# Zero-filling of the expert output buffer in DRAM during the dense FFN phase, with the matching completion counts

A Trainium2 kernel in raw Bass, reviewed for correctness before it was run.

## The reference

~~~python
import jax, jax.numpy as jnp
from jax import lax
import numpy as np
D_MODEL = 1024
BATCH = 1
SEQ = 512
DEPTH = 2
N_MIXERS = 2
N_HEADS = 8
QK_NOPE_DIM = 128
QK_ROPE_DIM = 64
V_HEAD_DIM = 128
Q_LORA_RANK = 512
KV_LORA_RANK = 256
ROPE_THETA = 10000.0
Q_BLOCK = 128
POOL_WINDOWS = (2, 4, 8, 16)
N_POOL_GROUPS = len(POOL_WINDOWS)
POOL_GROUP_DIM = D_MODEL // N_POOL_GROUPS
D_FF_DENSE = 2688
N_EXPERTS = 8
TOP_K = 2
D_FF_EXPERT = 1344
MOE_BLOCK = 256
RMS_EPS = 1e-6
N_MLA_LAYERS = (DEPTH + 1) // 2
N_POOL_LAYERS = DEPTH // 2
kernel_name = "hybrid_mla_pool_moe_decoder"
def rms_norm(x, g):
    xf = x.astype(jnp.float32)
    y = xf * lax.rsqrt(jnp.mean(xf * xf, axis=-1, keepdims=True) + RMS_EPS)
    return (y * g.astype(jnp.float32)).astype(x.dtype)
def rope_tables(positions):
    inv_freq = ROPE_THETA ** (-jnp.arange(0, QK_ROPE_DIM, 2, dtype=jnp.float32) / QK_ROPE_DIM)
    ang = positions.astype(jnp.float32)[..., None] * inv_freq
    return jnp.cos(ang), jnp.sin(ang)
def apply_rope(x, cos, sin):
    xf = x.astype(jnp.float32)
    x1, x2 = jnp.split(xf, 2, axis=-1)
    return jnp.concatenate([x1 * cos - x2 * sin, x2 * cos + x1 * sin], axis=-1).astype(x.dtype)
def mla(h, cos, sin, w_down, q_norm, w_uq, kv_norm, w_ukv, w_o):
    B, S, _ = h.shape
    down = h @ w_down
    c_q, c_kv, k_rope = jnp.split(down, [Q_LORA_RANK, Q_LORA_RANK + KV_LORA_RANK], axis=-1)
    q = (rms_norm(c_q, q_norm) @ w_uq).reshape(B, S, N_HEADS, QK_NOPE_DIM + QK_ROPE_DIM)
    q_nope, q_rope = q[..., :QK_NOPE_DIM], q[..., QK_NOPE_DIM:]
    q_rope = apply_rope(q_rope, cos[:, :, None, :], sin[:, :, None, :])
    k_rope = apply_rope(k_rope, cos, sin)
    kv = (rms_norm(c_kv, kv_norm) @ w_ukv).reshape(B, S, N_HEADS, QK_NOPE_DIM + V_HEAD_DIM)
    k_nope, v = kv[..., :QK_NOPE_DIM], kv[..., QK_NOPE_DIM:]
    scale = (QK_NOPE_DIM + QK_ROPE_DIM) ** -0.5
    q_nope = q_nope * scale
    q_rope = q_rope * scale
    outs = []
    for i in range(S // Q_BLOCK):
        q0, q1 = i * Q_BLOCK, (i + 1) * Q_BLOCK
        s = (jnp.einsum('bqhd,bkhd->bhqk', q_nope[:, q0:q1], k_nope[:, :q1])
             + jnp.einsum('bqhr,bkr->bhqk', q_rope[:, q0:q1], k_rope[:, :q1]))
        mask = jnp.arange(q0, q1)[:, None] >= jnp.arange(q1)[None, :]
        s = jnp.where(mask, s.astype(jnp.float32), -jnp.inf)
        p = jax.nn.softmax(s, axis=-1).astype(v.dtype)
        outs.append(jnp.einsum('bhqk,bkhd->bqhd', p, v[:, :q1]))
    o = jnp.concatenate(outs, axis=1).reshape(B, S, N_HEADS * V_HEAD_DIM)
    return o @ w_o
def multiscale_pool(h, pool_w, pool_scale):
    B, S, D = h.shape
    hf = h.astype(jnp.float32)
    t = jnp.arange(1, S + 1, dtype=jnp.float32)
    groups = []
    for g, w in enumerate(POOL_WINDOWS):
        hg = hf[..., g * POOL_GROUP_DIM:(g + 1) * POOL_GROUP_DIM]
        cs = jnp.cumsum(hg, axis=1)
        cs_lag = jnp.pad(cs[:, :S - w], ((0, 0), (w, 0), (0, 0)))
        cnt = jnp.minimum(t, float(w))[None, :, None]
        groups.append((cs - cs_lag) / cnt - hg)
    z = jnp.stack(groups, axis=2).astype(h.dtype)
    y = jnp.einsum('bsgc,gcd->bsgd', z, pool_w).reshape(B, S, D)
    return y * pool_scale
def swiglu(h, w_gate, w_up, w_down):
    return (jax.nn.silu(h @ w_gate) * (h @ w_up)) @ w_down
def moe_swiglu(h, router, w_gate, w_up, w_down):
    B, S, D = h.shape
    N = B * S
    NK = N * TOP_K
    xf = h.reshape(N, D)
    logits = (xf @ router).astype(jnp.float32)
    top_v, top_i = lax.top_k(logits, TOP_K)
    gates = jax.nn.softmax(top_v, axis=-1)
    flat_e = top_i.reshape(-1).astype(jnp.int32)
    flat_tok = jnp.arange(NK, dtype=jnp.int32) // TOP_K
    flat_g = gates.reshape(-1)
    order = jnp.argsort(flat_e)
    sorted_e = flat_e[order]
    counts = jnp.bincount(flat_e, length=N_EXPERTS).astype(jnp.int32)
    padded = (counts + MOE_BLOCK - 1) // MOE_BLOCK * MOE_BLOCK
    pad_end = jnp.cumsum(padded)
    pad_start = pad_end - padded
    start = jnp.cumsum(counts) - counts
    rank = jnp.arange(NK, dtype=jnp.int32) - start[sorted_e]
    dest = pad_start[sorted_e] + rank
    n_blocks = -(-NK // MOE_BLOCK) + N_EXPERTS
    P = n_blocks * MOE_BLOCK
    buf_tok = jnp.zeros((P,), jnp.int32).at[dest].set(flat_tok[order])
    buf_gate = jnp.zeros((P,), jnp.float32).at[dest].set(flat_g[order])
    block_e = jnp.clip(jnp.searchsorted(pad_end, jnp.arange(n_blocks, dtype=jnp.int32) * MOE_BLOCK,
                                        side='right'), 0, N_EXPERTS - 1).astype(jnp.int32)
    xb = xf[buf_tok].reshape(n_blocks, MOE_BLOCK, D)
    def expert_block(args):
        xblk, e = args
        return swiglu(xblk, w_gate[e], w_up[e], w_down[e])
    yb = lax.map(expert_block, (xb, block_e)).reshape(P, D)
    y = jnp.zeros((N, D), h.dtype).at[buf_tok].add(yb * buf_gate[:, None].astype(yb.dtype))
    return y.reshape(B, S, D)
def setup_inputs(seed: int = 0) -> dict:
    key = jax.random.key(seed)
    ks = iter(jax.random.split(key, 32))
    def w(shape, fan_in):
        return jax.random.normal(next(ks), shape, jnp.float32) * (fan_in ** -0.5)
    def gain(shape):
        return 1.0 + 0.05 * jax.random.normal(next(ks), shape, jnp.float32)
    LA, LB = N_MLA_LAYERS, N_POOL_LAYERS
    x = jax.random.normal(next(ks), (BATCH, SEQ, D_MODEL), jnp.float32)
    positions = (jnp.arange(SEQ, dtype=jnp.int32)[None, :]
                 + jax.random.randint(next(ks), (BATCH, 1), 0, 1024, dtype=jnp.int32))
    return {
        "x": x,
        "positions": positions,
        "attn_norm": gain((DEPTH, D_MODEL)),
        "ffn_norm": gain((DEPTH, D_MODEL)),
        "mla_w_down": w((LA, D_MODEL, Q_LORA_RANK + KV_LORA_RANK + QK_ROPE_DIM), D_MODEL),
        "mla_q_norm": gain((LA, Q_LORA_RANK)),
        "mla_w_uq": w((LA, Q_LORA_RANK, N_HEADS * (QK_NOPE_DIM + QK_ROPE_DIM)), Q_LORA_RANK),
        "mla_kv_norm": gain((LA, KV_LORA_RANK)),
        "mla_w_ukv": w((LA, KV_LORA_RANK, N_HEADS * (QK_NOPE_DIM + V_HEAD_DIM)), KV_LORA_RANK),
        "mla_w_o": w((LA, N_HEADS * V_HEAD_DIM, D_MODEL), N_HEADS * V_HEAD_DIM),
        "pool_w": w((LB, N_POOL_GROUPS, POOL_GROUP_DIM, POOL_GROUP_DIM), POOL_GROUP_DIM),
        "pool_scale": gain((LB, D_MODEL)),
        "ffn_w_gate": w((LA, D_MODEL, D_FF_DENSE), D_MODEL),
        "ffn_w_up": w((LA, D_MODEL, D_FF_DENSE), D_MODEL),
        "ffn_w_down": w((LA, D_FF_DENSE, D_MODEL), D_FF_DENSE),
        "moe_router": w((LB, D_MODEL, N_EXPERTS), D_MODEL),
        "moe_w_gate": w((LB, N_EXPERTS, D_MODEL, D_FF_EXPERT), D_MODEL),
        "moe_w_up": w((LB, N_EXPERTS, D_MODEL, D_FF_EXPERT), D_MODEL),
        "moe_w_down": w((LB, N_EXPERTS, D_FF_EXPERT, D_MODEL), D_FF_EXPERT),
        "final_norm": gain((D_MODEL,)),
    }
def reference(x, positions, attn_norm, ffn_norm, mla_w_down, mla_q_norm, mla_w_uq, mla_kv_norm,
              mla_w_ukv, mla_w_o, pool_w, pool_scale, ffn_w_gate, ffn_w_up, ffn_w_down,
              moe_router, moe_w_gate, moe_w_up, moe_w_down, final_norm):
    h = x
    cos, sin = rope_tables(positions)
    for layer in range(DEPTH):
        a = layer // 2
        hn = rms_norm(h, attn_norm[layer])
        if layer % N_MIXERS == 0:
            h = h + mla(hn, cos, sin, mla_w_down[a], mla_q_norm[a], mla_w_uq[a], mla_kv_norm[a],
                        mla_w_ukv[a], mla_w_o[a])
        else:
            h = h + multiscale_pool(hn, pool_w[a], pool_scale[a])
        hn = rms_norm(h, ffn_norm[layer])
        if layer % 2 == 0:
            h = h + swiglu(hn, ffn_w_gate[a], ffn_w_up[a], ffn_w_down[a])
        else:
            h = h + moe_swiglu(hn, moe_router[a], moe_w_gate[a], moe_w_up[a], moe_w_down[a])
    return rms_norm(h, final_norm)
_drawn_inputs = setup_inputs
def setup_inputs(seed=0):
    import zlib
    import numpy as np
    out = dict(_drawn_inputs(seed))
    spreads = {}
    factors = {'mla_q_norm': 2.741}
    for name, (base, spread) in spreads.items():
        noise = np.random.default_rng([zlib.crc32(name.encode()), seed]).standard_normal(out[name].shape)
        drawn = base * np.exp(spread * noise) if base else spread * noise
        out[name] = __import__('jax').numpy.asarray(drawn.astype(out[name].dtype))
    for name, factor in factors.items():
        out[name] = (out[name] * factor).astype(out[name].dtype)
    return out
~~~

## The kernel before

This version passed the check below.

Parts that the change does not touch are left out, as marked.

~~~python
from contextlib import ExitStack
import concourse.bass as bass
import numpy as np
from concourse import mybir
F32 = mybir.dt.float32
F32R = mybir.dt.float32r
BF16 = mybir.dt.bfloat16
I32 = mybir.dt.int32
ACT = mybir.ActivationFunctionType
ALU = mybir.AluOpType
AX = mybir.AxisListType
P = 128
D = 1024
S = 512
T = S // P
KD = D // P
H = 8
NOPE = 128
ROPE = 64
VD = 128
QR = 512
KVR = 256
DOWN = QR + KVR + ROPE
FF = 2688
FT = FF // P
FG = 3
FI = FT // FG
E = 8
FE = 1344
FEF = FE // P
FTAIL = FE - FEF * P
WINDOWS = (2, 4, 8, 16)
WMAX = max(WINDOWS)
GD = D // len(WINDOWS)
EPS = 1e-6
SCALE = (NOPE + ROPE) ** -0.5
NEG = -1e30
THETA = 10000.0
C = 144
CH = C // 2
NARROW = 128
JMAX = E + 2 * S // (C + 1) + 1
NJ = JMAX + 1
XZERO = -(-(JMAX + 2) * C // (FI * FG))
XROWS = FI * FG * XZERO
YPIECES = 2 * (FI - 2)
YZERO = -(-(JMAX - E) * C // YPIECES)
ZP = CH
MACTS = FEF + 1
AHEAD = 8
JUNITS = 3 * FEF + 2
NCOL = (512, 512, FE - 1024)
NU = 18
RAWS = 9
HIS = 6
GU_END = (4, 8, 14)
GU_AT = (0, 4, 10)
DN_AT = (8, 14, 16)
ROUND = 1.5 * 2.0 ** 23
TWO_PI = (6.28125, 0.00193500518798828125, 2 * np.pi - 6.28125 - 0.00193500518798828125)
PI_IN = 3.1415925
UNIT = 1024
SLOTS = 8
STAGES = 8
STAGES_OWN = 6
class plan_weights:
    def __init__(self):
# ... lines 68 to 76 left out
        add("wo", (4, 5, 6, 7, 2, 3, 0, 1), (0, 1, 2, 3, 4, 5, 0, 1))
        for _ in range(FI):
            add("ffn", (2, 3, 0, 1, 2, 3, 4, 5, 6), (2, 3, 4, 5, 0, 1, 2, 3, 4))
        add("pool", (7, 0), (5, 0))
# ... lines 81 to 113 left out
def trunk(nc, a, out):
    plan = plan_weights()
    with ExitStack() as ctx:
        base = {}
        def sb(name, shape, dt=F32):
            t = ctx.enter_context(nc.sbuf_tensor(name, shape, dt))
# ... lines 120 to 123 left out
        def sem(name):
            return ctx.enter_context(nc.semaphore(name))
        bank = [ctx.enter_context(nc.psum_tensor(f"bank{b}", [P, 512], F32)) for b in range(8)]
# ... lines 127 to 185 left out
        ckvT_hi, ckvT_lo = (m[:, 4 * S:6 * S].rearrange("p (k s) -> p k s", k=2) for m in (act_hi_mem, act_lo_mem))
        f_hi, f_lo = (m[:, 0:FG * S].rearrange("p (k s) -> p k s", k=FG) for m in (act_hi_mem, act_lo_mem))
        def view(at, n, k=None):
            v = scratch[:, at:at + n]
            return v if k is None else v.rearrange("p (k n) -> p k n", k=k)
        xn = view(0, T * D, T)
        zero_rows = scratch[:, 0:D]
        cn = view(5120, 1792, 2)
        krope_tmp = view(6912, 128, 2)
# ... lines 195 to 241 left out
        xbuf = nc.dram_tensor("xbuf", (XROWS, D), F32, kind="Internal").ap()
        ybuf = nc.dram_tensor("ybuf", (JMAX * C, D), F32, kind="Internal").ap()
# ... lines 244 to 253 left out
        xg_landed = sem("xg_landed")
        zero_stored = sem("zero_stored")
        zeros_ready = sem("zeros_ready")
        scattered = sem("scattered")
# ... lines 258 to 373 left out
        def _(sp):
# ... lines 375 to 413 left out
            for t in range(T):
                sp.dma_start(h[:, t, :], a["x"][0, t * P:(t + 1) * P, :]).then_inc(x_again[t], 16)
            with sp.Fori(0, FI) as i:
                for j in range(FG):
                    for q, w in enumerate((f_gate, f_up)):
                        load("ffn", 2 * j + q, lambda st: [(cols(st, 8, P), w[:, :, bass.ds(i * (FG * P) + j * P, P)])], i)
                for j in range(FG):
                    load("ffn", 2 * FG + j,
                         lambda st: [(st, a["ffn_w_down"][0, bass.ds(i * (FG * P) + j * P, P), :])], i)
            for j in range(2):
                load("pool", j, lambda st: [(cols(st, 4, GD), pool_w[:, 4 * j:4 * j + 4, :])])
# ... lines 425 to 456 left out
            expert_job(before_last, final=True)
            def unit(u, e, n):
                at = u % NU
                if 6 <= u < RAWS:
                    sp.wait_ge(n_y_left, 1)
                sp.wait_ge(n_used, n * NU + (u + 1))
                raw, sem_ = u_raw[u % RAWS], n_landed[u % RAWS]
                for f in range(3):
                    w = NCOL[f]
                    if GU_AT[f] <= at < GU_END[f]:
                        k = 2 * (at - GU_AT[f])
                        for q, m in enumerate((m_gate, m_up)):
                            sp.dma_start(raw[:, 2 * w * q:2 * w * q + 2 * w].rearrange("p (k n) -> p k n", k=2),
                                         m[bass.ds(e, 1), :, k:k + 2, 512 * f:512 * f + w].rearrange("o p k n -> p (o k) n")
                                         ).then_inc(sem_, 16)
                    elif at == NU - 1 and f == 2:
                        sp.dma_start(raw[0:FTAIL, 0:D], m_down[bass.ds(e, 1), FEF * P:FE, :].rearrange("o p n -> p (o n)")
                                     ).then_inc(sem_, 16)
                    elif DN_AT[f] <= at < DN_AT[f] + 2:
                        row = 512 * f + 256 * (at - DN_AT[f])
                        for c in (1, 0):
                            sp.dma_start(raw[:, c * D:(c + 1) * D],
                                         m_down[bass.ds(e, 1), row + c * P:row + (c + 1) * P, :].rearrange("o p n -> p (o n)")
                                         ).then_inc(sem_, 16)
            sp.wait_ge(mix_done, T)
            narrow = sp.value_load(table[0:1, NJ + 2:NJ + 3], min_val=1, max_val=JMAX)
            e_first = sp.value_load(table[0:1, bass.ds(before_last + 2, 1)], min_val=0, max_val=E - 1)
            for u in range(5):
                unit(u, e_first, 0)
            with sp.Fori(0, narrow) as n:
                job = job_of(n + before_last + 1)
                e = sp.value_load(table[0:1, bass.ds(job + 1, 1)], min_val=0, max_val=E - 1)
                e_next = sp.value_load(table[0:1, bass.ds(job + 2, 1)], min_val=0, max_val=E - 1)
                for u in range(5, NU + 5):
                    unit(u, e if u < NU else e_next, n)
            sp.wait_ge(out_stored, 16 * T)
        @block.gpsimd
        def _(pool):
            steps = [0]
            def link(ins):
                steps[0] += 1
                ins.then_inc(pool_step, 1)
                pool.wait_ge(pool_step, steps[0])
            g = nc.gpsimd
            g.memset(eps_t[:, :], EPS).then_inc(eps_ready, 1)
            g.memset(ident[:, :], 0.0)
            link(g.memset(ident_b[:, :], 0.0))
            for m in (ident, ident_b):
                last = g.affine_select(out=m[:, :], in_=m[:, :], compare_op=ALU.not_equal, fill=1.0, base=0,
                                       pattern=[[-1, P]], channel_multiplier=1)
            last.then_inc(consts_ready, 1)
            g.memset(causal[:, :], 0.0)
            g.memset(zeros[:, :], 0.0)
            g.memset(ones_b[:, :], 1.0)
            link(g.memset(before_b[:, :], 1.0))
            g.affine_select(out=causal[:, :], in_=causal[:, :], compare_op=ALU.is_ge, fill=NEG, base=0,
                            pattern=[[-1, P]], channel_multiplier=1)
            g.affine_select(out=before_b[:, :], in_=before_b[:, :], compare_op=ALU.is_ge, fill=0.0, base=-1,
                            pattern=[[1, P]], channel_multiplier=-1).then_inc(consts_ready, 1)
            pool.dma_start(gain_c[:, 0:QR], a["mla_q_norm"].partition_broadcast(P).rearrange("p o d -> p (o d)")
                           ).then_inc(gainc_landed, 16)
            pool.dma_start(gain_c[:, QR:], a["mla_kv_norm"].partition_broadcast(P).rearrange("p o d -> p (o d)")
                           ).then_inc(gainc_landed, 16)
            pool.dma_start(router[:, :, :], a["moe_router"][0].rearrange("(k p) e -> p k e", p=P),
                           allow_slow_non_contiguous=True).then_inc(router_landed, 16)
            g.iota(iota_e[:, :], [[1, E]], base=0, channel_multiplier=0, allow_small_or_imprecise_dtypes=True
                   ).then_inc(iotas_ready, 1)
            g.iota(iota_j[:, :], [[1, NJ]], base=0, channel_multiplier=0, allow_small_or_imprecise_dtypes=True
                   ).then_inc(iotas_ready, 1)
            for n, w in enumerate(WINDOWS):
                g.memset(band[:, n, :], 1.0 / w)
                g.iota(band0[:, n, :], [[1, WMAX]], base=1, channel_multiplier=0, allow_small_or_imprecise_dtypes=True
                       ).then_inc(pool_step, 1)
                steps[0] += 1
            pool.wait_ge(pool_step, steps[0])
            for n, w in enumerate(WINDOWS):
                g.tensor_scalar(band0[:, n, :], band0[:, n, :], float(w), None, ALU.min).then_inc(counts_ready, 1)
            pool.wait_ge(counts_inv, 1)
            for n, w in enumerate(WINDOWS):
                for m, width in ((band, P + WMAX), (band0, WMAX)):
                    link(g.affine_select(out=m[:, n, :], in_=m[:, n, :], compare_op=ALU.is_ge, fill=0.0, base=0,
                                         pattern=[[1, width]], channel_multiplier=-1))
                    link(g.affine_select(out=m[:, n, :], in_=m[:, n, :], compare_op=ALU.is_ge, fill=0.0, base=w - 1,
                                         pattern=[[-1, width]], channel_multiplier=1))
                link(g.tensor_tensor(band[:, n, 0:P], band[:, n, 0:P], ident[:, :], ALU.subtract))
                link(g.tensor_tensor(band0[:, n, :], band0[:, n, :], ident[:, 0:WMAX], ALU.subtract))
            pool.sem_inc(consts_ready, 1)
            pool.wait_ge(pv_done, H)
            pool.wait_ge(pT_dve, H)
            pool.wait_ge(xn_ready, T)
            g.iota(iota_c, [[1, C]], base=0, channel_multiplier=0, allow_small_or_imprecise_dtypes=True
                   ).then_inc(iotas_ready, 1)
            link(g.tensor_copy(band_first, band[:, :, :]))
            g.tensor_copy(band_first[:, :, 0:WMAX], band0[:, :, :]).then_inc(consts_ready, 1)
            pool.dma_start(gain, gains["ffn0"].partition_broadcast(P).rearrange("p o d -> p (o d)")).then_inc(gain_landed, 16)
            pool.wait_ge(xn_ready, 2 * T)
            pool.dma_start(gain, gains["attn1"].partition_broadcast(P).rearrange("p o d -> p (o d)")).then_inc(gain_landed, 16)
            pool.dma_start(pscale, a["pool_scale"].partition_broadcast(P).rearrange("p o d -> p (o d)")
                           ).then_inc(pscale_landed, 16)
            pool.wait_ge(xnT_done, 2 * T)
            g.memset(zero_rows, 0.0).then_inc(zeros_ready, 1)
            pool.wait_ge(zeros_ready, 1)
            for i in range(FI):
                for j in range(FG):
                    if j == 0:
                        pool.wait_ge(prod_ready, i * FG + 2)
                    elif j == 2 and i < FI - 1:
                        pool.wait_ge(h_ffn, i * 8 + 4)
                    at = (i * FG + j) * XZERO
                    pool.dma_start(xbuf[at:at + XZERO, :], zero_rows[0:XZERO, :]).then_inc(zero_stored, 16)
                for n in range(2 * i, min(2 * i + 2, YPIECES)):
                    at = JMAX * C - (n + 1) * YZERO
                    pool.dma_start(ybuf[at:at + YZERO, :], zero_rows[0:YZERO, :]).then_inc(zero_stored, 16)
            pool.wait_ge(xn_ready, 3 * T)
            pool.dma_start(gain, gains["ffn1"].partition_broadcast(P).rearrange("p o d -> p (o d)")).then_inc(gain_landed, 16)
            pool.wait_ge(placed, 1)
            pool.wait_ge(zero_stored, 16 * (FI * FG + YPIECES))
            for c in range(2 * T):
                pool.indirect_dma_start(out=xbuf, out_offset=bass.IndirectOffsetOnAxis(ap=dest[:, c:c + 1], axis=0),
                                        in_=xn[:, c % T, :], in_offset=None).then_inc(scattered, 16)
            pool.wait_ge(scattered, 16 * 2 * T)
            pool.sem_inc(yn_free, 1)
            pool.wait_ge(xT_done, 1)
            pool.dma_start(xg, xbuf[C:2 * C, :].rearrange("(k p) n -> p k n", p=CH)).then_inc(xg_landed, 16)
            pool.wait_ge(routed, 1)
            before_last = pool.value_load(table[0:1, NJ + 3:NJ + 4], min_val=1, max_val=JMAX - 1)
            with pool.Fori(0, before_last) as job:
                pool.wait_ge(xT_done, job + 2)
                pool.dma_start(xg, xbuf[bass.ds(job * C + 2 * C, C), :].rearrange("(k p) n -> p k n", p=CH)
                               ).then_inc(xg_landed, 16)
                pool.wait_ge(y_ready, job + 2)
                pool.wait_ge(y_ready_dve, job + 2)
                pool.dma_start(ybuf[bass.ds(job * C, C), :].rearrange("(k p) n -> p k n", p=CH), yn
                               ).then_inc(y_stored, 16)
                pool.wait_ge(xg_landed, job * 16 + 32)
                pool.wait_ge(y_stored, job * 16 + 16)
                pool.sem_inc(yn_free, 1)
            pool.wait_ge(xT_done, before_last + 2)
            pool.dma_start(n_x, xbuf[bass.ds(before_last * C + 2 * C, P), :]).then_inc(n_x_landed, 16)
            pool.wait_ge(n_y_left, 1)
            pool.wait_ge(n_y_right, 1)
            pool.dma_start(ybuf[bass.ds(before_last * C, C), :].rearrange("(k p) n -> p k n", p=CH), yn
                           ).then_inc(y_stored, 16)
            pool.wait_ge(y_stored, before_last * 16 + 16)
            pool.sem_inc(n_y_free, 1)
            narrow = pool.value_load(table[0:1, NJ + 2:NJ + 3], min_val=1, max_val=JMAX)
            with pool.Fori(0, narrow) as n:
                pool.wait_ge(n_x_turned, n + 1)
                job = job_of(n + before_last + 1)
                pool.dma_start(n_x, xbuf[bass.ds(job * C + 2 * C, P), :]).then_inc(n_x_landed, 16)
                pool.wait_ge(n_y_left, n + 2)
                pool.wait_ge(n_y_right, n + 2)
                pool.dma_start(ybuf[bass.ds(job * C, P), :], n_y[:, :]).then_inc(n_y_stored, 16)
                pool.wait_ge(n_x_landed, n * 16 + 32)
                pool.wait_ge(n_y_stored, n * 16 + 16)
                pool.sem_inc(n_y_free, 1)
            for t in range(T):
                for k in range(2):
                    pool.indirect_dma_start(out=y_in[:, 2 * t + k, :], out_offset=None, in_=ybuf,
                                            in_offset=bass.IndirectOffsetOnAxis(ap=dest[:, k * T + t:k * T + t + 1], axis=0)
                                            ).then_inc(y_gathered[2 * t + k], 16)
        @block.scalar
        def _(act):
            s = nc.scalar
            steps = [0]
            def link(ins):
                steps[0] += 1
                ins.then_inc(act_step, 1)
                act.wait_ge(act_step, steps[0])
            def split(name, j, i=0, job=0, n=UNIT, parts=P):
                st, sl = plan.stage(name, j), plan.slot(name, j, i)
                act.wait_ge(landed[st], plan.landed(name, j, i, job))
                s.copy(w_hi[0:parts, sl, 0:n], stage(st)[0:parts, 0:n]).then_inc(weight_hi, 1)
            def norm_std(q, t):
                link(s.activation(xn[:, t, :], h[:, t, :], ACT.Square, scale=D ** -0.5, accum_out=sumsq[:, q:q + 1]))
                s.activation(rms[:, q:q + 1], sumsq[:, q:q + 1], ACT.Sqrt, bias=eps_t[:, 0:1]).then_inc(std_ready, 1)
            def norm_hi(q, t, banks=(0, 1)):
                act.wait_ge(xnT_done, q + 1)
                for b in range(2):
                    last = s.copy(hnT_hi[:, 4 * b:4 * b + 4, t * P:(t + 1) * P],
                                  bank[banks[b]][:, :].rearrange("p (k n) -> p k n", k=4))
                last.then_inc(xnT_hi, 1)
            act.dma_start(posi[:, :], a["positions"].rearrange("o (t p) -> p (o t)", p=P),
                          allow_slow_non_contiguous=True).then_inc(pos_landed, 16)
            act.dma_start(freq, a["rope_freq"].partition_broadcast(P).rearrange("p o d -> p (o d)")
                          ).then_inc(freq_landed, 16)
            act.wait_ge(eps_ready, 1)
            s.activation(warm[:, 0:1], eps_t[:, 0:1], ACT.Sqrt)
            def x_std(t):
                act.wait_ge(x_landed[t], 16)
                norm_std(t, t)
            def c_std_of(t):
                if t < T - 1:
                    act.wait_ge(c_done, t + 1)
                else:
                    act.wait_ge(down_freed, KD)
                b = 4 + 2 * (t % 2)
                s.activation(cn[:, t % 2, 0:QR], bank[b][:, :], ACT.Square, scale=QR ** -0.5, accum_out=sumsq[:, 16 + t:17 + t])
                link(s.activation(cn[:, t % 2, QR:QR + KVR], bank[b + 1][:, 0:KVR], ACT.Square, scale=KVR ** -0.5,
                                  accum_out=sumsq[:, 20 + t:21 + t]))
                s.activation(rms[:, 16 + t:17 + t], sumsq[:, 16 + t:17 + t], ACT.Sqrt, bias=eps_t[:, 0:1])
                s.activation(rms[:, 20 + t:21 + t], sumsq[:, 20 + t:21 + t], ACT.Sqrt, bias=eps_t[:, 0:1]).then_inc(c_std, 1)
            def c_hi(t):
                act.wait_ge(cT_done, t + 1)
                tok = slice(t * P, (t + 1) * P)
                s.copy(cqT_hi[:, :, tok], bank[2][:, :].rearrange("p (k n) -> p k n", k=4))
                s.copy(kr_hi[:, tok], bank[3][:, 2 * P:3 * P])
                s.copy(ckvT_hi[:, :, tok], bank[3][:, 0:2 * P].rearrange("p (k n) -> p k n", k=2)).then_inc(cT_hi, 1)
            x_std(0)
            for k in range(2):
                split("down", k, n=DOWN)
            norm_hi(0, 0)
            for k in range(2, 4):
                split("down", k, n=DOWN)
            x_std(1)
            for k in range(4, 8):
                split("down", k, n=DOWN)
            norm_hi(1, 1)
            x_std(2)
            x_std(3)
            act.wait_ge(trig_ready, 1)
            s.activation(sin_t[:, :, 32:64], trig_arg[:, 0], ACT.Sin)
            s.activation(cos_t[:, :, 0:32], trig_arg[:, 1], ACT.Sin)
            s.activation(cos_t[:, :, 32:64], trig_arg[:, 1], ACT.Sin)
            s.activation(sin_t[:, :, 0:32], trig_arg[:, 2], ACT.Sin).then_inc(trig_done, 1)
            c_std_of(0)
            norm_hi(2, 2)
# ... lines 684 to 692 left out
                act.wait_ge(q_done, 2 * pair + (hd + 1))
                s.mul(qn_hi[:, hd, :], bank[4][:, :], SCALE).then_inc(q_hi, 1)
            def k_out(pair, hd):
                act.wait_ge(k_done, 2 * pair + (hd + 1))
                s.copy(kn_hi[:, hd, :], bank[5][:, :]).then_inc(k_hi, 1)
            def q2_out(pair, hd):
                act.wait_ge(q2_done, 2 * pair + (hd + 1))
                s.copy(q2[:, hd, :], bank[4][:, :]).then_inc(q2_ready, 1)
            def rope_q_hi(t):
                act.wait_ge(rope_turned, t + 1)
                s.mul(rotated[t][:, :, 0, :], turned[t % 2].rearrange("p (h n) -> p h n", h=H), SCALE).then_inc(rope_hi, 1)
            c_hi(2)
            c_std_of(3)
            split("pair", 1)
            rope_q_hi(0)
            c_hi(3)
            for t in range(1, T):
                rope_q_hi(t)
            q_out(0, 0)
            k_out(0, 0)
            q2_out(0, 0)
            act.wait_ge(rope_done, T)
            for j in range(2):
                split("pair", j, 1)
            q_out(0, 1)
            k_out(0, 1)
            q2_out(0, 1)
            def attention(pair, more, between):
                def exps(hd):
                    for qb in range(T):
                        n = (qb + 1) * P
                        at = qb * (qb + 1) // 2 * P
                        col = 4 * hd + qb
                        act.wait_ge(max_ready, pair * 8 + col + 1)
                        s.activation(probs[:, hd, at:at + n], bank[qb][:, 0:n], ACT.Exp, bias=neg_max[:, col:col + 1],
                                     accum_out=row_sum[:, col:col + 1]).then_inc(exp_ready, 1)
                def turned(hd):
                    act.wait_ge(pT_done, pair * 2 + hd + 1)
                    s.copy(probsT[:, 0:512], bank[0][:, :])
                    s.copy(probsT[:, 896:1280], bank[2][:, 0:384]).then_inc(pT_act, 1)
                def head_out(hd):
                    act.wait_ge(pv_done, pair * 2 + hd + 1)
                    s.copy(oT_hi[:, bass.ds(pair * 2 + hd, 1), :], bank[3][:, :].unsqueeze(1)).then_inc(o_hi, 1)
                exps(0)
                between(0)
                if more:
                    q_out(pair + 1, 0)
                turned(0)
                if more:
                    k_out(pair + 1, 0)
                    q2_out(pair + 1, 0)
                head_out(0)
                exps(1)
                between(1)
                if more:
                    q_out(pair + 1, 1)
                turned(1)
                if more:
                    k_out(pair + 1, 1)
                    q2_out(pair + 1, 1)
                between(2)
                head_out(1)
                between(3)
            def next_pair(pair):
                def between(place):
                    if 1 <= place <= 2:
                        act.wait_ge(q_done, pair * 2 + 2)
                        act.wait_ge(k_done, pair * 2 + 2)
                        split("pair", place - 1, pair + 2)
                return between
            for pair in range(H // 2 - 2):
                attention(pair, True, next_pair(pair))
            attention(H // 2 - 2, True, lambda place: [split("wo", k) for k in ((0,), (1, 2), (3,), (4, 5))[place]])
            act.wait_ge(k_done, H)
            attention(H // 2 - 1, False, lambda place: [split("wo", k) for k in ((6,), (7,), (), ())[place]])
            def ffn_split(j):
                act.wait_ge(wo_freed, 5 + j)
                split("ffn", j)
            for t in range(T):
                if t == T - 1:
                    ffn_split(0)
                    norm_hi(T + 2, 2)
                    ffn_split(1)
                act.wait_ge(h_attn, t + 1)
                norm_std(T + t, t)
                if 0 < t < T - 1:
                    norm_hi(T + t - 1, t - 1)
            norm_hi(2 * T - 1, T - 1, banks=(2, 3))
            ffn_split(2)
            ffn_split(3)
            def ffn_act(i, j):
                act.wait_ge(gu_done, i * FG + j + 1)
                s.activation(f_silu[:, j % 2, :], bank[2 * (j % 2)][:, :], ACT.Silu).then_inc(silu_ready, 1)
                act.wait_ge(prod_ready, i * FG + j + 1)
                s.copy(f_hi[:, j, :], f_act[:, j % 2, :]).then_inc(act_hi, 1)
            def ffn(i, following):
                ffn_act(i, 0)
                for j in range(4, 9):
                    split("ffn", j, i)
                ffn_act(i, 1)
                ffn_act(i, 2)
                following()
            with act.Fori(0, FI - 1) as i:
                ffn(i, lambda: [split("ffn", j, i + 1) for j in range(4)])
            def last_splits():
                s.activation(warm[:, 0:1], eps_t[:, 0:1], ACT.Sqrt)
                for j in range(2):
                    act.wait_ge(pool_scaled, j + 1)
                    split("pool", j)
            ffn(FI - 1, last_splits)
            act.wait_ge(zero_stored, 16 * (FI * FG + YPIECES))
            for t in range(T):
                act.wait_ge(h_ffn, 8 * (FI - 1) + 4 + t + 1)
                norm_std(2 * T + t, t)
            for d in range(KD):
                act.wait_ge(z_done, d + 1)
                s.copy(zT_hi[:, d, :], bank[d][:, :]).then_inc(z_hi, 1)
            def rows_T(t):
                act.wait_ge(xnT_done, 2 * T + t + 1)
                s.copy(xnT[t % 2][:, 0:4, :], bank[6][:, :].rearrange("p (k n) -> p k n", k=4)).then_inc(xnT_hi, 1)
            for t in range(T):
                act.wait_ge(h_mix, t + 1)
                norm_std(3 * T + t, t)
                if t == 2:
                    rows_T(0)
            for t in range(1, T):
                rows_T(t)
            act.wait_ge(chosen, 1)
            s.activation(gate1[:, :], gate1[:, :], ACT.Exp).then_inc(exp_gate, 1)
            act.wait_ge(routed, 1)
            act.sem_inc(y_ready, 1)
            before_last = act.value_load(table[0:1, NJ + 3:NJ + 4], min_val=1, max_val=JMAX - 1)
            def unit_hi(u, n):
                rows, size = n_size(u)
                act.wait_ge(n_landed[u % RAWS], n_landings(u, n))
                act.wait_ge(n_used, n * NU + (u + RAWS - HIS + 1))
                s.copy(u_hi[u % HIS][0:rows, 0:size], u_raw[u % RAWS][0:rows, 0:size]).then_inc(n_hi, 1)
            def expert_job(job, final=False):
                used = job * JUNITS + AHEAD
                def silu(par, count):
                    act.wait_ge(expert_used, used + count)
                    s.activation(e_silu[:, par, :], bank[2 * par][:, 0:C], ACT.Silu).then_inc(silu_ready, 1)
                silu(0, 2)
                with act.Fori(0, (FEF - 2) // 2) as i:
                    silu(1, i * 6 + 4)
                    silu(0, i * 6 + 7)
                silu(1, JUNITS - 4)
                act.wait_ge(expert_used, used + (JUNITS - 2))
                act.wait_ge(prod_ready, job * MACTS + (FT + MACTS - 1))
                s.activation(e_silu[0:FTAIL, 0, :], bank[0][0:FTAIL, 0:C], ACT.Silu)
                s.copy(e_up[0:FTAIL, :], bank[0][FTAIL:P, 0:C]).then_inc(silu_ready, 1)
                if final:
                    act.wait_ge(xT_done, job + 2)
                    for b, k0, k1 in ((1, 0, 3), (7, 3, 6), (3, 6, 8)):
                        last = s.copy(nx_hi[:, k0:k1, :],
                                      bank[b][:, 0:(k1 - k0) * C].rearrange("p (k n) -> p k n", n=C)[:, :, 0:P])
                    last.then_inc(n_x_hi, 1)
                    unit_hi(0, 0)
                    unit_hi(1, 0)
                act.wait_ge(expert_used, used + JUNITS)
                for b, k0, k1 in ((4, 0, 3), (5, 3, 6), (6, 6, 8)):
                    last = s.copy(yT[:, k0:k1, :], bank[b][:, 0:(k1 - k0) * C].rearrange("p (k n) -> p k n", n=C))
                last.then_inc(yT_ready, 1)
                if final:
                    unit_hi(2, 0)
                act.wait_ge(y_nat_done, job + 1)
                act.wait_ge(yn_free, job + 1)
                for b in range(2):
                    last = s.copy(yn[:, 0, b * 512:b * 512 + 512], bank[4 + b][0:CH, :])
                last.then_inc(n_y_left if final else y_ready, 1)
            with act.Fori(0, before_last) as job:
                expert_job(job)
            expert_job(before_last, final=True)
            unit_hi(3, 0)
            unit_hi(4, 0)
            act.dma_start(gain, gains["final"].partition_broadcast(P).rearrange("p o d -> p (o d)")).then_inc(final_landed, 16)
            narrow = act.value_load(table[0:1, NJ + 2:NJ + 3], min_val=1, max_val=JMAX)
            def narrow_job(n):
                used = n * NU + RAWS
                def silu(f):
                    act.wait_ge(n_used, used + GU_END[f])
                    act.wait_ge(n_prod, n * 3 + (f + 1))
                    s.activation(na_silu[:, 0:NCOL[f]], bank[2 * (f % 2)][:, 0:NCOL[f]], ACT.Silu).then_inc(n_silu, 1)
                def act_hi_out(f):
                    act.wait_ge(n_turned, n * 3 + (f + 1))
                    if f < 2:
                        s.copy(na_hi[f][:, :, :], bank[6][:, :].rearrange("p (c n) -> p c n", c=4)).then_inc(n_act_hi, 1)
                    else:
                        s.copy(na_hi[0][:, 0:2, :], bank[6][:, 0:2 * P].rearrange("p (c n) -> p c n", c=2))
                        s.copy(na_hi[0][0:FTAIL, 2, :], bank[6][0:FTAIL, 2 * P:3 * P]).then_inc(n_act_hi, 1)
                for u in (5, 6, 7, 8):
                    unit_hi(u, n)
                silu(0)
                for u in (9, 10):
                    unit_hi(u, n)
                act_hi_out(0)
                for u in (11, 12):
                    unit_hi(u, n)
                silu(1)
                for u in (13, 14, 15):
                    unit_hi(u, n)
                act_hi_out(1)
                for u in (16, 17, 18):
                    unit_hi(u, n)
                silu(2)
                act.wait_ge(n_x_turned, n + 1)
                for b in range(2):
                    last = s.copy(nx_hi[:, 4 * b:4 * b + 4, :], bank[2 + b][:, :].rearrange("p (k n) -> p k n", k=4))
                last.then_inc(n_x_hi, 1)
                unit_hi(19, n)
                act_hi_out(2)
                for u in (20, 21, 22):
                    unit_hi(u, n)
                act.wait_ge(n_used, used + NU)
                act.wait_ge(n_y_free, n + 1)
                s.copy(n_y[:, 0:512], bank[4][:, :]).then_inc(n_y_left, 1)
            with act.Fori(0, narrow) as n:
                narrow_job(n)
            s.activation(warm[:, 0:1], eps_t[:, 0:1], ACT.Sqrt)
            for t in range(T):
                act.wait_ge(h_final, t + 1)
# ... lines 914 to 922 left out
        def _(pe):
# ... lines 924 to 1149 left out
            def ffn(i, first=False):
                for j in range(FG):
                    if j == 2:
                        pe.wait_ge(prod_ready, i * FG + 1)
                    if first and j == 0:
                        last = first_tile()
# ... lines 1156 to 1158 left out
                    last.then_inc(gu_done, 1)
                sl = [weights("ffn", 2 * FG + j, i) for j in range(FG)]
                pe.wait_ge(act_lo, i * FG + 2)
                for half in range(2):
                    at = slice(512 * half, 512 * half + 512)
                    for j in range(FG):
                        if j == 2 and half == 0:
                            pe.wait_ge(act_lo, i * FG + 3)
                        for t in range(T):
                            if j == 0 and half:
# ... lines 1169 to 1171 left out
                            last = mm3(bank[4 + t][:, :], f_hi[:, j, tok(t)], f_lo[:, j, tok(t)],
                                       w_hi[:, sl[j], at], w_lo[:, sl[j], at], j == 0, j == FG - 1)
                            if j == FG - 1:
                                last.then_inc(ffn_done, 1)
            ffn(0, first=True)
            with pe.Fori(0, FI - 1) as i:
                ffn(i + 1)
            pe.wait_ge(consts_ready, 4)
# ... lines 1180 to 1395 left out
        def _(dve):
# ... lines 1397 to 1621 left out
            def ffn_act(i, j):
                n = i * FG + j + 1
                dve.wait_ge(silu_ready, n)
                v.tensor_tensor(f_act[:, j % 2, :], f_silu[:, j % 2, :], bank[2 * (j % 2) + 1][:, :], ALU.mult
# ... lines 1626 to 1635 left out
            def ffn(i, following, scaling=None):
# ... lines 1637 to 1643 left out
                for half in range(2):
                    following(half)
                    at = slice(512 * half, 512 * half + 512)
                    for t in range(T):
                        dve.wait_ge(ffn_done, i * 8 + 4 * half + t + 1)
                        v.tensor_tensor(h[:, t, at], bank[4 + t][:, :], h[:, t, at], ALU.add).then_inc(h_ffn, 1)
            with dve.Fori(0, FI - 1) as i:
                ffn(i, lambda half: [split("ffn", 2 * half + j, i + 1) for j in range(2)])
            ffn(FI - 1, lambda half: split("pool", half), pool_scale)
            for t in range(T):
                norm_rows(2 * T + t, t)
# ... lines 1655 to 1866 left out
_INS = ["x", "positions", "attn_norm", "ffn_norm", "mla_w_down", "mla_q_norm", "mla_w_uq", "mla_kv_norm", "mla_w_ukv",
        "mla_w_o", "pool_w", "pool_scale", "ffn_w_gate", "ffn_w_up", "ffn_w_down", "moe_router", "moe_w_gate", "moe_w_up",
        "moe_w_down", "final_norm"]
def kernel(**inputs):
# ... lines 1871 to 1875 left out
    args = {name: nc.dram_tensor(f"in_{name}", v.shape, mybir.dt.from_np(v.dtype), kind="ExternalInput").ap()
            for name, v in arrays.items()}
    out = nc.dram_tensor("out_0", (1, S, D), F32, kind="ExternalOutput").ap()
# ... lines 1879 to 1882 left out
~~~

## The change

Narrow expert jobs store only 128 of the 144 rows that a job owns in `ybuf`, so the last 16 rows of such a job would stay unwritten. Jobs 0 and 1 are always wide and the rows of jobs 8 and up are already zeroed, so the change adds one 16-row zero store for each of jobs 2 to 7. The stores are spread over the dense FFN groups beside the existing zero stores. The two engines that wait for all zero stores get the larger total.

~~~diff
--- before.py
+++ after.py
@@ -563,15 +563,18 @@
                     elif j == 2 and i < FI - 1:
                         pool.wait_ge(h_ffn, i * 8 + 4)
                     at = (i * FG + j) * XZERO
                     pool.dma_start(xbuf[at:at + XZERO, :], zero_rows[0:XZERO, :]).then_inc(zero_stored, 16)
+                if 0 < i < E - 1:
+                    at = (i + 1) * C + P
+                    pool.dma_start(ybuf[at:at + C - P, :], zero_rows[0:C - P, :]).then_inc(zero_stored, 16)
                 for n in range(2 * i, min(2 * i + 2, YPIECES)):
                     at = JMAX * C - (n + 1) * YZERO
                     pool.dma_start(ybuf[at:at + YZERO, :], zero_rows[0:YZERO, :]).then_inc(zero_stored, 16)
             pool.wait_ge(xn_ready, 3 * T)
             pool.dma_start(gain, gains["ffn1"].partition_broadcast(P).rearrange("p o d -> p (o d)")).then_inc(gain_landed, 16)
             pool.wait_ge(placed, 1)
-            pool.wait_ge(zero_stored, 16 * (FI * FG + YPIECES))
+            pool.wait_ge(zero_stored, 16 * (FI * FG + YPIECES + E - 2))
             for c in range(2 * T):
                 pool.indirect_dma_start(out=xbuf, out_offset=bass.IndirectOffsetOnAxis(ap=dest[:, c:c + 1], axis=0),
                                         in_=xn[:, c % T, :], in_offset=None).then_inc(scattered, 16)
             pool.wait_ge(scattered, 16 * 2 * T)
@@ -799,9 +802,9 @@
                 for j in range(2):
                     act.wait_ge(pool_scaled, j + 1)
                     split("pool", j)
             ffn(FI - 1, last_splits)
-            act.wait_ge(zero_stored, 16 * (FI * FG + YPIECES))
+            act.wait_ge(zero_stored, 16 * (FI * FG + YPIECES + E - 2))
             for t in range(T):
                 act.wait_ge(h_ffn, 8 * (FI - 1) + 4 + t + 1)
                 norm_std(2 * T + t, t)
             for d in range(KD):
~~~

## The check

The check is the build for the chip, then a run in the instruction-level simulator with its race detector on. The run must end, and the outputs must be finite and agree with the reference within bounds. The ways it can end:

A. it passes
B. a data race: two accesses to the same memory (SBUF, PSUM or DRAM) that nothing orders, a PSUM bank conflict among them
C. a semaphore race: a wait that different increments can meet, or an increment or clear that is not ordered with a wait and can change what the wait sees
D. deadlock or hang: instructions wait on each other for ever, whether the build finds the cycle, the simulator stops, or the run times out
E. NaN or inf turns up in an output or on the way
F. wrong values: finite, but they differ from the reference by more than the check allows
G. a read of memory that was never written or still holds another tile's data, or an access out of bounds
H. the build refuses the kernel: no space, an operand or instruction that the hardware rules do not allow, or a check of the builder such as low-precision accumulation
I. the chip stops the program with an error

## The review, before the run

**Constants.** `C` = 144, `P` = 128, `E` = 8 and `FI` = 7. `JMAX` = 8 + 1024 // 145 + 1 = 16, so `ybuf` has 2304 rows. `YPIECES` = 10, and `YZERO` = ceil(1152 / 10) = 116.

**Counts on `zero_stored`.** The loop issues 21 stores to `xbuf`. It issues 10 `ybuf` pieces, two per trip for i = 0..4. The new branch `0 < i < E - 1` adds i = 1..6, which is 6 stores. The total is 37, and both shown waits now ask for 16 * (21 + 10 + 6) = 592. Every wait is for the full total, so sharing one semaphore among stores in flight is harmless. No hang follows from the arithmetic.

**Indices and shapes.** `at = (i + 1) * C + P` gives 416, 560, 704, 848, 992 and 1136. Each store covers 16 rows, the tails of jobs 2 to 7, all inside 2304. The source `zero_rows[0:16, :]` matches [16, 1024] in F32. Jobs 0 and 1 are always wide, because `before_last` is at least 1 and the final wide job follows it.

**Source buffer.** `zero_rows` is `scratch[:, 0:D]`, shared with `xn`. The memset is ordered before the stores by `pool.wait_ge(zeros_ready, 1)`. ACT's `norm_std(2 * T + t, t)` overwrites it only after waiting for all 592. DVE's normalised rows presumably follow ACT through `std_ready`. Safe.

**Later accesses to `ybuf`.** Pool waits for 592 before the scatters, hence before any `y_stored` or `n_y_stored` store and before the gathers. Wide stores that rewrite a tail, and gathers that read it, are ordered after the zeroing.

**Extra Pool stores and progress.** They wait on nothing new. The `prod_ready` wait at i = 6 is for 20, and the FFN supplies 21. ACT reaches its wait after its last FFN work, so there is no cycle.

**Zero stores against each other.** This is the least trusted place. The old pieces run down from the end: `at = JMAX * C - (n + 1) * YZERO`. For n = 9 that is 2304 - 1160 = 1144, and the piece covers rows 1144..1259. Only 1152 rows were needed. Rounding `YZERO` up makes the last piece reach 8 rows into job 7.

The new store at i = 6 starts at 7 * 144 + 128 = 1136 and covers 1136..1151. Rows 1144..1151 are therefore written by both DMAs. Before the change the extra 8 rows met only later job stores, which the full wait ordered.

The n = 9 piece is issued at i = 4 and the job 7 tail at i = 6. Between them Pool waits on `prod_ready` and `h_ffn`, which report FFN compute and say nothing about a zero store having landed. The first wait on `zero_stored` comes after both have been issued.

Both go out on the Pool queue, but the Trainium skill's DMA page says that two DMAs through the same engine are not ordered, and that only the completion semaphore orders their writes. This is an unordered write-write pair in DRAM. The stores for jobs 2 to 6 end at row 1007 or below and touch no other zero store.

**Values.** Both writers store zero, so the result is right in either order. Only the race detector can object. It might let the pair pass if it treats one queue as ordered, or if it compares only transfers in flight at the same time, since two FFN groups lie between them. A detector that works from semaphore order should report it.

**Numerics, NaN, build.** No compute changes, no PSUM bank is touched, and the new DMA has the same form as its neighbours. An elided third wait on the old total would be met earlier, but none is visible.

Chances: A 34%, B 59%, C 2%, D 1%, E 0.5%, F 1%, G 1%, H 1%, I 0.5%.

Forecast: B

## The result

The version failed with a data race.

~~~text
RaceCondition: Single-core race (core 0)
WRITE(ybuf) without proper synchronization with prior op WRITE(ybuf) that updates zero_stored to 464, but this WRITE only waited on zero_stored >= 0. Both are SDMA packets (numbered per (queue, engine) ring, over the whole run, in the order their producers registered them): prior is packets on SWDGE queue 0 (qPoolDynamic) engines 0,1,2,3,4,5,6,7,8,9,10,11,12,13,14,15 (#34 on engine 0); current is packets on SWDGE queue 0 (qPoolDynamic) engines 0,1,2,3,4,5,6,7,8,9,10,11,12,13,14,15 (#42 on engine 0): the two DMAs spray these bytes over their engines differently (or the simulator does not know w [cut]
Prior Instruction I-964 :  PL DMACopy out=[dt.float32@ybuf_set+1171456:[[1024, 116], [1, 1024]]] in=[dt.float32@scratch_set:[[9216, 116], [1, 1024]]] queue=qPoolDynamic mode=Copy oob_is_err=True cce_op=AluOpType.bypass single_packet=False ant_dge_precooked=False  update:S[zero_stored]+=16
Current Instruction I-975 :  PL DMACopy out=[dt.float32@ybuf_set+1163264:[[1024, 16], [1, 1024]]] in=[dt.float32@scratch_set:[[9216, 16], [1, 1024]]] queue=qPoolDynamic mode=Copy oob_is_err=True cce_op=AluOpType.bypass single_packet=False ant_dge_precooked=False  update:S[zero_stored]+=16
~~~

## The repair

A later version passed the same check. Against the failing version:

~~~diff
--- before.py
+++ after.py
@@ -560,19 +560,20 @@
                 for j in range(FG):
                     if j == 0:
                         pool.wait_ge(prod_ready, i * FG + 2)
                     elif j == 2 and i < FI - 1:
                         pool.wait_ge(h_ffn, i * 8 + 4)
                     at = (i * FG + j) * XZERO
                     pool.dma_start(xbuf[at:at + XZERO, :], zero_rows[0:XZERO, :]).then_inc(zero_stored, 16)
                 if 0 < i < E - 1:
                     at = (i + 1) * C + P
-                    pool.dma_start(ybuf[at:at + C - P, :], zero_rows[0:C - P, :]).then_inc(zero_stored, 16)
+                    rows = min(C - P, JMAX * C - YPIECES * YZERO - at)
+                    pool.dma_start(ybuf[at:at + rows, :], zero_rows[0:rows, :]).then_inc(zero_stored, 16)
                 for n in range(2 * i, min(2 * i + 2, YPIECES)):
                     at = JMAX * C - (n + 1) * YZERO
                     pool.dma_start(ybuf[at:at + YZERO, :], zero_rows[0:YZERO, :]).then_inc(zero_stored, 16)
             pool.wait_ge(xn_ready, 3 * T)
             pool.dma_start(gain, gains["ffn1"].partition_broadcast(P).rearrange("p o d -> p (o d)")).then_inc(gain_landed, 16)
             pool.wait_ge(placed, 1)
             pool.wait_ge(zero_stored, 16 * (FI * FG + YPIECES + E - 2))
             for c in range(2 * T):
                 pool.indirect_dma_start(out=xbuf, out_offset=bass.IndirectOffsetOnAxis(ap=dest[:, c:c + 1], axis=0),
~~~

## Why

**The fault.** Two zero stores write the same eight rows of `ybuf`, and nothing orders one after the other.

The older store comes from `at = JMAX * C - (n + 1) * YZERO`. With `JMAX * C` = 2304 and `YZERO` = ceil(1152 / 10) = 116, the piece for n = 9 starts at 2304 - 1160 = 1144 and covers rows 1144..1259. The ten pieces need only rows 1152 and up. Rounding `YZERO` up makes the last piece reach 8 rows below 1152, into the tail of job 7.

The new store uses `at = (i + 1) * C + P` and always writes `C - P` = 16 rows. At i = 6 it covers rows 1136..1151. Rows 1144..1151 belong to both stores.

**The tool's message.** A row is 1024 elements.

- The prior write is at `ybuf_set+1171456`, and 1171456 / 1024 = 1144, with 116 rows. It is the n = 9 piece.
- The current write is at `ybuf_set+1163264`, and 1163264 / 1024 = 1136, with 16 rows. It is the new store at i = 6.
- Trip 0 issues 5 stores on `zero_stored`, and trips 1 to 4 issue 6 each. The n = 9 piece, last in trip 4, is the 29th, and 29 * 16 = 464, the value in the message.
- Trip 5 issues 4 more and trip 6 issues 3 to `xbuf`, so the new store is the 37th. The gap of 8 DMAs matches `#34` and `#42` on engine 0.

"only waited on zero_stored >= 0" means that Pool had waited on no zero store by then. The waits between the two are on `prod_ready` and `h_ffn`, which count FFN compute and not a landed DMA. The first wait on `zero_stored` comes after the loop.

Both stores use one queue, `qPoolDynamic`, and that did not help. The message says that the two DMAs spray these bytes over their engines differently, or that the simulator does not know something; the text is cut there. The DMA page of the Trainium skill says in general that nothing orders DMAs across the 16 engines, and that the ordering an author has is the completion semaphore.

**The repair.** The line that removes the fault is `rows = min(C - P, JMAX * C - YPIECES * YZERO - at)`, used in both slices of the DMA below it. `JMAX * C - YPIECES * YZERO` is 1144, the lowest row that the old pieces write. At i = 6, `at` is 1136, so `rows` is 8 and the store covers 1136..1143. At i = 5, `at` is 992 and 1144 - 992 = 152, so the store keeps its 16 rows, and the earlier trips do too.

This is a cure. The overlap is gone, and each row of the job 7 tail is still zeroed once, the upper eight by the n = 9 piece. The number of stores stays 37, so the totals of 16 * 37 = 592 on Pool and ACT are still right. The shown repair changes nothing else.

**Not settled.** The cut message does not show whether the checker knew the spread of the bytes or merely lacked it. Waiting for the n = 9 piece's completion directly before the i = 6 store should also order the pair; as the stores share `zero_stored`, a wait placed there has to be for all 36 stores issued before it (16 * 36 = 576) or on a semaphore of its own, not for 464. That was not run.

## On a chip

It should do no harm on a chip: both DMAs write zeros from `zero_rows`, so the eight rows end as zero in either order, and the full wait for 592 stands before the scatters and before the later job stores and gathers. This rests on the code; the skill's DMA page confirms that the order itself is not guaranteed, and no chip run is shown.

## The review in hindsight

The review was right and named the exact pair. The deciding step was to work the old pieces out to their last one instead of trusting the 1152 rows they were meant for: "Rounding `YZERO` up makes the last piece reach 8 rows into job 7." Setting 1144..1259 against 1136..1151 then gave the overlap.

It also weighed two ways out. It read the `prod_ready` and `h_ffn` waits between the stores as no proof that a DMA had landed, and it did not accept the shared Pool queue as an order. It kept apart the values, which are zero either way, from the ordering, which is what the race detector judges.

The 34% left for a pass rested on how the checker treats one queue and distance in time. The code could not settle that, and the run did for this pair: the store was flagged on the same queue, eight DMAs later.

## What to carry to other kernels

When a change adds a fill beside existing fills, compute the first and last row of every piece, and look hard at piece sizes rounded up, whose last piece can run past the range it was meant for. Two DMAs that write the same bytes need an order between them, such as a wait on the first one's completion semaphore, even on one queue and even if both write the same value. Where several DMAs in flight share that semaphore, a partial count does not show which of them has landed. A wait on compute progress that does not itself depend on the first DMA's completion does not count as that order.
